# A change to a kernel

A Trainium2 kernel in raw Bass. Each change is traced through the code before it is run; then its result is given, and at the end why.

## The inputs

From the reference program:

~~~python
D_MODEL = 1024
BATCH = 1
SEQ = 1024
DEPTH = 2
GRID_W = 64
CTX_LEN = 256
MIX_WIDTH = D_MODEL
F_GROUPS = 4
F_CH = MIX_WIDTH // 2 // F_GROUPS
F_WIDTH = F_GROUPS * F_CH
H_DIFF = 4
DH = MIX_WIDTH // 2 // H_DIFF // 2
DV = 2 * DH
QK_WIDTH = H_DIFF * 2 * DH
ATT_WIDTH = H_DIFF * DV
F0 = 0
Q0 = F0 + F_WIDTH
K0 = Q0 + QK_WIDTH
V0 = K0 + QK_WIDTH
G0 = V0 + ATT_WIDTH
EVEN_IN = G0 + MIX_WIDTH
CONV_WIDTH = MIX_WIDTH
CONV_K = 3
ODD_IN = 4 * CONV_WIDTH
N_EVEN = (DEPTH + 1) // 2
N_ODD = DEPTH // 2
ROPE_BASE = 10000.0
Q_BLOCK = 128
EPS = 1e-6
ATTN_SCALE = DH ** -0.5
DEPTH_2 = 1
D_RG = D_MODEL
RG_BLOCK_W = 256
RG_BLOCKS = D_RG // RG_BLOCK_W
CONV_W = 4
RG_C = 8.0
HG_EXPAND = 128
HG_HEADS = D_MODEL // HG_EXPAND
HG_DK = HG_EXPAND
HG_DV = D_MODEL // HG_HEADS
HG_CHUNK = 32
F_MIN = 1e-30
D_FF = 4 * D_MODEL
NORM_EPS = 1e-6
SPLIT_SIZES = (D_RG, D_RG, HG_HEADS * HG_DK, HG_HEADS * HG_DK, HG_HEADS * HG_DV, HG_HEADS * HG_DV, D_MODEL, D_MODEL)
def setup_inputs(seed=0):
    out = dict(first_inputs(seed))
    for name, value in second_inputs(seed + 1).items():
        if name != "x":
            out[name + "_2"] = value
    return out
def setup_inputs(seed=0):
    import zlib
    import numpy as np
    out = dict(_drawn_inputs(seed))
    spreads = {}
    factors = {'even_q_norm': 8.0,
     'even_k_norm': 8.0,
     'even_lambda_q1': 8.0,
     'even_lambda_q2': 3.228,
     'even_subln': 6.681,
     'norm_mix_2': 7.257,
     'b_r_2': 45.131,
     'b_i_2': 35.306,
     'hg_norm_2': 24.88,
     'norm_mlp_2': 18.59,
     'norm_final_2': 7.419,
     'conv_b_2': 6.322}
    for name, (base, spread) in spreads.items():
        noise = np.random.default_rng([zlib.crc32(name.encode()), seed]).standard_normal(out[name].shape)
        drawn = base * np.exp(spread * noise) if base else spread * noise
        out[name] = __import__('jax').numpy.asarray(drawn.astype(out[name].dtype))
    for name, factor in factors.items():
        out[name] = (out[name] * factor).astype(out[name].dtype)
    return out
~~~

## The kernel

This version passes the check below. Parts that the changes do not touch are left out, as marked.

~~~python
import concourse.bass as bass
from concourse import mybir
import numpy as np
F32 = mybir.dt.float32
F32R = mybir.dt.float32r
I32 = mybir.dt.int32
ALU = mybir.AluOpType
ACT = mybir.ActivationFunctionType
AX = mybir.AxisListType
P = 128
D = 1024
N = 1024
NC = 256
NK = NC + N
KT = D // P
# ... lines 16 to 92 left out
def build(nc, I, out_dram):
    names = {}
    def sem(name):
        if name not in names:
            names[name] = nc.alloc_semaphore(name)
        return names[name]
# ... lines 99 to 104 left out
    Wraw = at("Wraw", 64 * KB, [2, KT, P])
    Whi = at("Whi", 72 * KB, [2, KT, P], F32R)
    Wlo = at("Wlo", 80 * KB, [2, KT, P], F32R)
# ... lines 108 to 134 left out
    X = at("X", x0, [KT, N])
# ... lines 136 to 165 left out
    kT = at("kT", x0 + 16 * KB, [HEADS, NK])
    vT = at("vT", x0 + 36 * KB, [10, 4 * P])
    s0 = x0 + 56 * KB
    qsq = at("qsq", s0, [NK])
    qR = at("qR", s0 + 5 * KB, [NK])
# ... lines 171 to 173 left out
    kraw = at("kraw", x0 + 46 * KB, [2, NK])
    qzs = at("qzs", y0 + 28 * KB, [N])
    exp0 = [at(f"exp0{s}", off, [NK]) for s, off in enumerate((16 * KB, 21 * KB, 26 * KB))]
    exp1 = [at(f"exp1{s}", off, [NK]) for s, off in enumerate((48 * KB, 53 * KB))]
    kh = [at(f"kh{h}", off, [NK], F32R) for h, off in enumerate((32 * KB, 37 * KB, 42 * KB, 58 * KB))]
    kl = at("kl", x0 + 16 * KB, [HEADS, NK], F32R)
    obig = at("obig", x0 + 56 * KB, [32, 2 * DH])
    probT = at("probT", x0 + 72 * KB, [2, 10, P])
    early = [[at(f"early{b}{m}", x0 + off, [NK]) for m, off in enumerate(pair)]
# ... lines 183 to 186 left out
    acol = at("acol", x0 + 82 * KB, [3, 16])
    ocol = at("ocol", x0 + 82 * KB + 256, [96])
    osc = at("osc", t0, [2, 4, P])
    S0, S1, PT, OUT = 0, NK, 2 * NK, 3 * NK
# ... lines 191 to 194 left out
    def rows_in(b):
        return bank(4, P) if b in (BLOCKS - 3, BLOCKS - 2) else PS[:, OUT:OUT + P]
# ... lines 197 to 243 left out
    qsqh = at("qsqh", low, [NK], F32R)
    qsql = at("qsql", low + 5 * KB, [NK], F32R)
# ... lines 246 to 253 left out
    PS = nc.alloc_psum_tensor("PS", [P, 4096], F32)
    def acc(s):
        return PS[:, s * 1024:(s + 1) * 1024]
    def bank(b, n=512, off=0):
        return PS[:, b * 512 + off:b * 512 + off + n]
    w_loaded = [sem("w_loaded0"), sem("w_loaded1")]
    hi_ready, lo_ready = sem("hi_ready"), sem("lo_ready")
# ... lines 261 to 299 left out
    CONV_SLOT = (0, 12, 8, 4)
# ... lines 301 to 304 left out
    def conv_raw(g):
        return (Wraw2, Wraw)[g % 2]
# ... lines 307 to 317 left out
    def raw_of(n):
        return (Wraw2, Wraw)[n % 4 // 2][:, n % 2, :, :]
# ... lines 320 to 327 left out
    def down_acc(o):
        return PS[:, 2048 * (1 - o // 2 % 2) + 1024 * (o % 2):2048 * (1 - o // 2 % 2) + 1024 * (o % 2) + 1024]
# ... lines 330 to 337 left out
    def last_acc(n):
        return PS[:, 2048 + 1024 * n:3072 + 1024 * n] if n < 2 else bank(4 + (n - 2) % 4)
# ... lines 340 to 363 left out
    def sp_program(sp):
        def unit_from(u, slot, dst, src):
            need = sp.snap(u + 1)
            sp.wait_ge(sem("rows_cleared"), 1)
            sp.wait_ge(lo_ready, need)
            sp.dma_start(dst, src).then_inc(w_loaded[slot], 16)
        def unit_at(u, col, m):
            sp.wait_ge(lo_ready, u + 1)
            sp.dma_start(Wraw[:, u % 2, :, :], m[:, :, col:col + P]).then_inc(w_loaded[u % 2], 16)
        def units(phase, n_iter, cols, m):
            n = len(cols)
            with sp.Fori(1, n_iter + 1) as i:
                for j, (off, step) in enumerate(cols):
                    col = sp.snap(i * step + (off - step))
                    unit_from(i * n + (BASE[phase] + j - n), j % 2, Wraw[:, j % 2, :, :], m[:, :, bass.ds(col, P)])
# ... lines 379 to 381 left out
        for h in range(2):
            c = slice(h * 512, h * 512 + 512)
            for j in range(4):
                sp.dma_start(X[:, 2 * j:2 * j + 2, c], xk[:, 2 * j:2 * j + 2, c]).then_inc(sem(f"slot_loaded{4 * h + j}"), 16)
# ... lines 386 to 413 left out
        sp.wait_ge(sem("s0_psum"), 3 * BLOCKS)
        sp.wait_ge(sem("s1_psum"), 3 * BLOCKS)
        for h in range(2):
            c = slice(h * 512, h * 512 + 512)
            sp.dma_start(X[:, :, c], xk[:, :, c]).then_inc(sem("x_back"), 16)
# ... lines 419 to 421 left out
        def conv_loads(g):
            if g == 1:
                sp.wait_ge(lo_ready, BASE["oi"] + 3 + 3)
# ... lines 425 to 431 left out
        for k in (0, 4):
            sp.dma_start(x_kept[:, k:k + 4, :], X[:, k:k + 4, :]).then_inc(sem("stored"), 16)
        for g in range(1, CONV_PAIRS):
            conv_loads(g)
        sp.wait_ge(sem("part_lo"), 7 * (CONV_PAIRS - 1))
        for n in range(2):
            u = BASE["oo"] + n
            sp.dma_start(conv_raw(CONV_PAIRS)[:, n, :, :], squares["oo"][:, :, n * P:n * P + P]).then_inc(w_loaded[u % 2], 16)
        sp.wait_ge(sem("stored"), 32)
        for j in (0, 2, 1, 3):
            if j == 1:
                unit_at(BASE["oo"] + 2, 2 * P, squares["oo"])
            sp.wait_ge(sem("yo_lo"), max(Y_ORDER.index(2 * j), Y_ORDER.index(2 * j + 1)) + 1)
            sp.dma_start(X[:, 2 * j:2 * j + 2, :], x_kept[:, 2 * j:2 * j + 2, :]).then_inc(sem(f"piece_loaded{j}"), 16)
        projection_weights(BASE["oo"], squares["oo"], 3)
        with sp.Fori(0, 4) as i:
            for j, off in enumerate([0, 128, 1024, 1152, None, None, 6144, 6272]):
                u = i * 8 + (BASE["rg"] + j)
                if off is None:
                    blk = sp.snap(i * 1)
                    m = (w_r, w_i)[j - 4]
                    unit_from(u, j % 2, Wraw[:, j % 2, 0:4, :].rearrange("p (k m) c -> p k (m c)", k=2),
                              m[:, bass.ds(blk, 1), :, :].rearrange("p b k m -> p (b k) m"))
                else:
                    col = sp.snap(i * 256 + off)
                    unit_from(u, j % 2, Wraw[:, j % 2, :, :], w_in2[:, :, bass.ds(col, P)])
        with sp.Fori(0, 4) as i:
            for j in range(10):
                col = sp.snap(i * 256 + ((2048, 3072, 4096, 5120, 7168)[j % 5] + 128 * (j // 5)))
                unit_from(i * 10 + (BASE["hg"] + j), j % 2, Wraw[:, j % 2, :, :], w_in2[:, :, bass.ds(col, P)])
        projection_weights(BASE["ho"], squares["ho"])
        for u in range(FIRST):
            unit_at(UP + u, u * P, w_up)
        def raw_load(n, dst, rows):
            sp.dma_start(dst, rows).then_inc(sem(f"slot_loaded{n % 4}"), 16)
        def pair_loads(g):
            n = pair_load(g)
            for u in range(2):
                sp.wait_ge(sem("part_lo"), CONV_PRODUCTS + down_event(g // 2 - 1, 2 * (g % 2) + u) + 1)
                col = (FIRST + 2 * g + u) * P
                raw_load(n + u, raw_of(n + u), w_up[:, :, col:col + P])
        def down_loads(c):
            for d in range(4):
                if c >= 0:
                    sp.wait_ge(sem("part_lo"), CONV_PRODUCTS + block_event(7 * (2 * c + d // 2) + A22) + 1)
                elif d >= 2:
                    sp.wait_ge(lo_ready, UP + 3 + d)
                n, t = down_load(c, d), FIRST + 4 * c
                raw_load(n, raw_of(n).rearrange("p (k a) m -> p k (a m)", k=4), w_down[:, t:t + 4, 256 * d:256 * d + 256])
        down_loads(-1)
        for g in range(PAIRS):
            pair_loads(g)
            if g % 2 and g < 12:
                down_loads(g // 2)
        for n in range(14):
            if n < 2:
                sp.wait_ge(sem("part_lo"), CONV_PRODUCTS + block_event(7 * (PAIRS - 2) + A22) + 1)
            elif n < 4:
                sp.wait_ge(sem("part_lo"), CONV_PRODUCTS + block_event(7 * (PAIRS - 1) + A22) + 1)
            else:
                sp.wait_ge(sem("part_lo"), CONV_PRODUCTS + last_event(n - 4) + 1)
            o = n if n < 8 else n - 6
            raw_load(last_load(n), raw_of(last_load(n))[:, 0:4, :], w_down[:, 28:32, o * P:o * P + P])
        ok = out_dram.rearrange("p (k n) -> p k n", k=KT)
        for h in range(2):
            c = slice(h * 512, h * 512 + 512)
            for a, b in ((0, 2), (2, 4), (4, 6), (6, 7), (7, 8)) if h else ((0, 2), (2, 4), (4, 6), (6, 8)):
                sp.wait_ge(sem("out_ready"), 8 * h + b)
                sp.dma_start(ok[:, a:b, c], X[:, a:b, c]).then_inc(sem("stored"), 16)
        sp.wait_ge(sem("stored"), 32 + 16 * 9)
    def pool_program(pool):
        def split(u, slot, tiles=KT):
            pool.wait_ge(hi_ready, u + 1)
            pool.tensor_tensor(Wlo[:, slot, 0:tiles, :], Wraw[:, slot, 0:tiles, :],
                               Whi[:, slot, 0:tiles, :].bitcast(F32), ALU.subtract).then_inc(lo_ready, 1)
        def splits(a, b):
            with pool.Fori(0, (b - a) // 2) as i:
                for s in range(2):
                    split(i * 2 + (a + s), (a + s) % 2)
        def split_by_halves(u, slot):
            pool.wait_ge(sem("hi_half"), HALVED.index(u) + 1)
            pool.tensor_tensor(Wlo[:, slot, 0:4, :], Wraw[:, slot, 0:4, :], Whi[:, slot, 0:4, :].bitcast(F32),
                               ALU.subtract).then_inc(sem("lo_half"), 1)
            pool.wait_ge(hi_ready, u + 1)
            pool.tensor_tensor(Wlo[:, slot, 4:8, :], Wraw[:, slot, 4:8, :], Whi[:, slot, 4:8, :].bitcast(F32),
                               ALU.subtract).then_inc(lo_ready, 1)
        pool.sem_inc(lo_ready, 2)
        splits(0, 2)
        split_by_halves(2, 0)
        split(3, 1)
        def add_rotated(c):
            pool.wait_ge(sem("rows_made"), KT + c + 1)
            dst, off = (qT, 0) if c < 4 else (kT, NC)
            pool.tensor_tensor(dst[:, c % 4, off:off + N], qz[:, :], qzs[:, :], ALU.add).then_inc(sem("rows_ready"), 1)
        split(4, 0)
        split(5, 1)
        for c in range(8):
            pool.wait_ge(sem("qsq_ready"), c + 1)
            n = N if c < 4 else NK
            pool.tensor_tensor(qsql[:, 0:n], qsq[:, 0:n], qsqh[:, 0:n].bitcast(F32), ALU.subtract).then_inc(sem("kl_ready"), 1)
            if c < 4:
                split(6 + c, c % 2)
            if c:
                add_rotated(c - 1)
            if c >= 4:
                split(6 + c, c % 2)
        add_rotated(7)
        splits(14, BASE["eo"])
        split(BASE["eo"], 0)
        pool.wait_ge(sem("ada_summed"), 32)
        pool.wait_ge(acc_ready, LAST_GATE + 3)
        def scores_done(b):
            pool.wait_ge(sem("s0_psum"), 3 * (b + 1))
            pool.wait_ge(sem("s1_psum"), 3 * (b + 1))
        def keys_split(h):
            scores_done(h)
            pool.tensor_copy(kh[h][:, :], kT[:, h, :])
            pool.drain()
            pool.tensor_tensor(kl[:, h, :], kT[:, h, :], kh[h][:, :].bitcast(F32), ALU.subtract).then_inc(sem("kl_ready"), 1)
        def block_query(b):
            q = qT[:, b % HEADS, (b // HEADS) * P:(b // HEADS + 1) * P]
            if b >= 6:
                scores_done(b - 2)
            pool.tensor_copy(qh[:, b % 2, :], q)
            pool.drain()
            pool.tensor_tensor(ql[:, b % 2, :], q, qh[:, b % 2, :].bitcast(F32), ALU.subtract).then_inc(sem("rows_ready"), 1)
        for b in range(HEADS, BLOCKS):
            if b < 2 * HEADS:
                keys_split(b - HEADS)
            block_query(b)
            if b == 8:
                split(BASE["eo"] + 1, 1)
            if 9 <= b < 17:
                k = (b - 9) // 2
                if b % 2:
                    pool.tensor_copy(Hh[:, k, :], Y[:, k, :])
                    pool.drain()
                else:
                    pool.tensor_tensor(Bh[:, k, :], Y[:, k, :], Hh[:, k, :].bitcast(F32), ALU.subtract).then_inc(sem("yf_split"), 1)
        split_by_halves(BASE["eo"] + 2, 0)
        split(BASE["eo"] + 3, 1)
        splits(BASE["eo"] + 4, BASE["oi"] + 2)
        def conv_token_low():
            pool.wait_ge(sem("t_ready"), 8)
            for k in range(4):
                pool.wait_ge(sem("t_hi"), k + 1)
                pool.tensor_tensor(Ol[:, k, :], Of[:, k, :], Oh[:, k, :].bitcast(F32), ALU.subtract).then_inc(sem("t_lo"), 1)
        def conv_low(p, raw):
            pool.wait_ge(sem("part_hi"), p + 1)
            pool.tensor_tensor(part_of(Wlo, conv_place(p)), raw, part_of(Whi, conv_place(p)).bitcast(F32), ALU.subtract).then_inc(sem("part_lo"), 1)
        def conv_first_sums(g):
            top, bot = conv_raw(g)[:, 0, :, :], conv_raw(g)[:, 1, :, :]
            pool.wait_ge(sem(f"slot_loaded{4 + g % 2}"), 16 + 32 * (g // 2 + 1))
            pool.tensor_tensor(S3[:, :, :], top[:, 0:4, :], bot[:, 0:4, :], ALU.subtract).then_inc(sem("s_ready"), 1)
            pool.tensor_tensor(bot[:, 0:4, :], bot[:, 0:4, :], bot[:, 4:8, :], ALU.add).then_inc(sem("s_ready"), 1)
        def conv_pair(g):
# ... lines 588 to 592 left out
            pool.tensor_tensor(top[:, 0:4, :], bot[:, 0:4, :], top[:, 0:4, :], ALU.subtract).then_inc(sem("s_ready"), 1)
            pool.drain()
            conv_low(7 * g + A12, top[:, 4:8, :])
            pool.tensor_tensor(top[:, 4:8, :], top[:, 4:8, :], top[:, 0:4, :], ALU.subtract).then_inc(sem("s_ready"), 1)
# ... lines 597 to 609 left out
        for n in range(2):
            pool.wait_ge(hi_ready, BASE["oo"] + n + 1)
            pool.tensor_tensor(Wlo[:, n, :, :], conv_raw(CONV_PAIRS)[:, n, :, :], Whi[:, n, :, :].bitcast(F32), ALU.subtract).then_inc(lo_ready, 1)
# ... lines 613 to 625 left out
        sub, add = ALU.subtract, ALU.add
        def part_low(p, raw):
            pool.wait_ge(sem("part_hi"), CONV_PRODUCTS + block_event(p) + 1)
            pool.tensor_tensor(part_of(Wlo, block_place(p)), raw, part_of(Whi, block_place(p)).bitcast(F32), sub).then_inc(sem("part_lo"), 1)
# ... lines 630 to 661 left out
        def down_low(c, d):
            pool.wait_ge(sem("part_hi"), CONV_PRODUCTS + down_event(c, d) + 1)
            pool.tensor_tensor(slot_of(Wlo, down_place(c, d)), raw_of(down_load(c, d)),
                               slot_of(Whi, down_place(c, d)).bitcast(F32), sub).then_inc(sem("part_lo"), 1)
# ... lines 666 to 676 left out
        for n in range(14):
            pool.wait_ge(sem("part_hi"), CONV_PRODUCTS + last_event(n) + 1)
            pool.tensor_tensor(part_of(Wlo, last_place(n)), raw_of(last_load(n))[:, 0:4, :],
                               part_of(Whi, last_place(n)).bitcast(F32), sub).then_inc(sem("part_lo"), 1)
    gate = lambda l: 24 * l + 16
    COPY, IDN, SQRT, SQUARE = ACT.Copy, ACT.Identity, ACT.Sqrt, ACT.Square
    def act_program(act):
        def split(u, slot, load, tiles=KT):
            act.wait_ge(w_loaded[slot], load)
            act.wait_ge(acc_ready, u + 1)
            if isinstance(u, int) and u in HALVED:
                act.activation(Whi[:, slot, 0:4, :], Wraw[:, slot, 0:4, :], COPY).then_inc(sem("hi_half"), 1)
                act.activation(Whi[:, slot, 4:8, :], Wraw[:, slot, 4:8, :], COPY).then_inc(hi_ready, 1)
                return
            act.activation(Whi[:, slot, 0:tiles, :], Wraw[:, slot, 0:tiles, :], COPY).then_inc(hi_ready, 1)
        def split_next(i, n, b, tiles=KT):
            b += 1
            if b < UNITS:
                split(i * n + b, b % 2, i * (8 * n) + 16 * (b // 2 + 1), tiles)
        def projection(i, base, shift):
            sqs, sacc = norm_rows(i)
            def square(n):
# ... lines 699 to 704 left out
                if n == 0:
                    act.activation(sacc[:, :, :].rearrange("p h n -> p (h n)"), X[:, 0, :], SQUARE).then_inc(sem("sq_ready"), 1)
                elif n == 1:
                    act.activation(sqs[:, :, :].rearrange("p h n -> p (h n)"), X[:, 1, :], SQUARE).then_inc(sem("sq_ready"), 1)
                else:
                    act.activation(sqs[:, n % 2, :], X[:, k, h * 512:h * 512 + 512], SQUARE).then_inc(sem("sq_ready"), 1)
# ... lines 711 to 742 left out
        for n in range(2 * KT):
# ... lines 744 to 747 left out
            act.activation(xsq[:, n % 12, :], X[:, k, h * 512:h * 512 + 512], SQUARE).then_inc(sem("xsq_ready"), 1)
# ... lines 749 to 752 left out
        def rows_out(j):
            act.wait_ge(sem("ada_psum"), 2 * j + 2)
            act.activation(mrow[:, :, :], PS[:, 6 * 512:8 * 512].rearrange("p (t n) -> p t n", t=2)[:, :, 0:256], COPY).then_inc(sem("m_copied"), 1)
# ... lines 756 to 782 left out
        def context_modulate(tiles):
            for k in tiles:
# ... lines 785 to 804 left out
        def qk_square(c):
# ... lines 806 to 814 left out
            if c >= 4:
                act.activation(qsqh[:, N:NK], bank(6, NC), SQUARE)
                act.activation(qsq[:, N:NK], bank(6, NC), SQUARE)
# ... lines 818 to 820 left out
            if c >= 4:
                act.activation(kraw[:, c % 2, N:NK], bank(6, NC), COPY).then_inc(sem("ctx_free"), 1)
            act.activation((qraw if c < 4 else kraw)[:, c % 2, 0:N], acc(u % 2), COPY).then_inc(acc_free[u % 2], 1)
            split_next(0, 2, u + 1)
        def qk_root(c):
# ... lines 826 to 828 left out
            if c >= 4:
                act.activation(qR[:, N:NK], bank(7, NC), SQRT, bias=EPSC, scale=1.0 / DH)
            act.drain().then_inc(sem("qroot"), 1)
        def v_copy(c):
# ... lines 833 to 839 left out
            act.activation(qsq[:, N:NK], bank(6, NC), COPY)
# ... lines 841 to 884 left out
        def exps(b):
            for m in range(2):
                act.wait_ge(sem("negmax"), 2 * b + m + 1)
                if b >= 4 and m:
                    act.wait_ge(sem("weights_ready"), b - 1)
                act.activation(weights_of(b, m)[:, :], PS[:, (S0, S1)[m]:(S0, S1)[m] + NK], ACT.Exp,
                               bias=acol[:, b % 3, 5 + m:6 + m], accum_out=acol[:, b % 3, 7 + m:8 + m]).then_inc(sem("exp_ready"), 1)
        def weights_out(b):
# ... lines 893 to 895 left out
            act.activation(probT[:, b % 2, :, :].rearrange("p t n -> p (t n)"), PS[:, PT:PT + NK], COPY).then_inc(sem("pt_ready"), 1)
        def output_out(b):
            act.wait_ge(sem("o_psum"), b + 1)
            act.activation(obig[:, b, :], rows_in(b), IDN, scale=acol[:, b % 3, 9:10])
            act.activation(osq[:, b % 2, :], rows_in(b), SQUARE, scale=acol[:, b % 3, 9:10],
# ... lines 901 to 937 left out
        def conv_token_high(i):
            for k in range(4):
                act.wait_ge(sem("t_ready"), (1 + k, 5 + k, 8, 9 + k)[i])
                slot = CONV_SLOT[i] + k
                act.activation(Oh[:, slot, :], Of[:, slot, :], COPY).then_inc(sem("t_hi"), 1)
        def conv_high(p):
# ... lines 944 to 955 left out
            act.activation(part_of(Whi, conv_place(p)), made, COPY).then_inc(sem("part_hi"), 1)
# ... lines 957 to 972 left out
        def split_behind_pairs(n):
# ... lines 974 to 976 left out
            act.activation(Whi[:, n, :, :], conv_raw(CONV_PAIRS)[:, n, :, :], COPY).then_inc(hi_ready, 1)
# ... lines 978 to 1146 left out
        def block_high(p):
# ... lines 1148 to 1161 left out
            act.activation(part_of(Whi, block_place(p)), made, COPY).then_inc(sem("part_hi"), 1)
        def down_high(c, d):
# ... lines 1164 to 1171 left out
            act.activation(slot_of(Whi, down_place(c, d)), raw_of(n), COPY).then_inc(sem("part_hi"), 1)
        def last_high(n):
# ... lines 1174 to 1178 left out
            act.activation(part_of(Whi, last_place(n)), raw_of(last_load(n))[:, 0:4, :], COPY).then_inc(sem("part_hi"), 1)
# ... lines 1180 to 1225 left out
    def dve_program(dve):
        stt, tt, ts = dve.scalar_tensor_tensor, dve.tensor_tensor, dve.tensor_scalar
        def projection(i, base, add_to, gain, shift):
# ... lines 1229 to 1231 left out
            def residual(n):
                if i == 3:
                    dve.wait_ge(sem("last_ready"), n + 1)
                    k, c = (n if n < 8 else n - 6), slice(0, 1024) if n < 2 else slice(0, 512) if n < 8 else slice(512, 1024)
                    add_to(X[:, k, c], last_acc(n)[:, 0:c.stop - c.start], k).then_inc(sem("last_free"), 1)
# ... lines 1237 to 1239 left out
                if n < 2:
                    if i == 1:
                        dve.wait_ge(sem(f"piece_loaded{n // 2}"), 128)
                    add_to(X[:, n, :], acc(u % 2), n).then_inc(acc_free[u % 2], 1)
                else:
# ... lines 1245 to 1247 left out
                    add_to(X[:, k, h * 512:h * 512 + 512], acc(u % 2)[:, 0:512], k).then_inc(acc_free[u % 2], 1)
# ... lines 1249 to 1263 left out
            def scaled(h, k):
                c = slice(h * 512, h * 512 + 512)
                if i == 3:
                    stt(X[:, k, c], X[:, k, c], gain(k), sum_bank(3, h), ALU.mult, ALU.mult).then_inc(sem("out_ready"), 1)
                else:
                    made = made_rows(i, h, k)
                    stt(made, X[:, k, c], gain(k), sum_bank(i, h), ALU.mult, ALU.mult).then_inc(sem("tn_ready"), 1)
            def low(h, k):
# ... lines 1272 to 1274 left out
                stt(L[:, k, c], made, shift(k), H[:, k, c].bitcast(F32), ALU.add, ALU.subtract).then_inc(sem("norm_lo"), 1)
# ... lines 1276 to 1315 left out
        tt(small[:, 0:8], lbl, lbl, ALU.subtract).then_inc(sem("dve_setup"), 1)
# ... lines 1317 to 1340 left out
        def scaled_half(n):
            k, c = n // 2, slice(n % 2 * 512, n % 2 * 512 + 512)
            stt(tnx[:, n % 4, :], X[:, k, c], A0[:, k:k + 1], Rx[:, c], ALU.mult, ALU.mult).then_inc(sem("x_tn"), 1)
        def low_half(n):
            k, c = n // 2, slice(n % 2 * 512, n % 2 * 512 + 512)
            dve.wait_ge(sem("x_hi"), n + 1)
            stt(Hl[:, k, c], tnx[:, n % 4, :], M[:, k, 0:1], Hh[:, k, c].bitcast(F32), ALU.add, ALU.subtract).then_inc(sem("x_lo"), 1)
# ... lines 1348 to 1400 left out
        tt(LB, sm, sm, ALU.subtract)
# ... lines 1402 to 1408 left out
        tt(NLAM, small[:, 9:10], small[:, 8:9], ALU.subtract)
# ... lines 1410 to 1412 left out
        def fold(g):
# ... lines 1414 to 1418 left out
            tt(fo[:, 0:513], head, tail, ALU.subtract)
# ... lines 1420 to 1422 left out
            tt(folds[:, 1, :], fe[:, 0:256], fe[:, 512:256:-1], ALU.subtract)
            tt(folds[:, 2, :], fo[:, 0:256], fo[:, 512:256:-1], ALU.subtract)
# ... lines 1425 to 1428 left out
        def fourier_out(g):
            ce, co = bank(6, 257), bank(7, 256)
            se, so = sines[:, 0, 1:256], sines[:, 1, :]
            dve.wait_ge(sem("sine_copied"), g + 1)
            tt(Y[:, g, 2:512:2], ce[:, 1:256], se, ALU.subtract)
            tt(Y[:, g, 1022:512:-2], ce[:, 1:256], se, ALU.add)
            tt(Y[:, g, 1:512:2], co, so, ALU.subtract)
            tt(Y[:, g, 1023:511:-2], co, so, ALU.add)
            dve.tensor_copy(Y[:, g, 0:513:512], ce[:, 0:257:256])
            dve.drain().then_inc(sem("fourier_out"), 1)
        def context_low(tiles):
            for k in tiles:
                dve.wait_ge(sem("c_hi"), k + 1)
                tt(Hcl[:, k, :], tnc[:, k % 2, :], Hch[:, k, :].bitcast(F32), ALU.subtract).then_inc(sem("rows_made"), 1)
        fold(0)
        dve.wait_ge(sem("c_root"), 1)
        dve.reciprocal(Rc[:, :], Rc[:, :])
        fold(1)
        for k in range(KT):
            tt(Xc[:, k, :], Xc[:, k, :], Rc[:, :], ALU.mult).then_inc(sem("c_scaled"), 1)
        context_low(range(4))
        fold(2)
        context_low(range(4, KT))
        fourier_out(0)
        fold(3)
        fourier_out(1)
        fourier_out(2)
        dve.wait_ge(sem("rope_loaded"), 16)
        for c in range(8):
            ph, n, dst, off = ("q", N, qT, 0) if c < 4 else ("k", NK, kT, NC)
            if c == 1:
                fourier_out(3)
            g = QG if ph == "q" else P1[:, COL1["even_k_norm"]:COL1["even_k_norm"] + 1]
            s, hd = c % 2, c % 4
            dve.wait_ge(sem("qroot"), c + 1)
            dve.wait_ge(acc_free[s], (BASE[ph] + hd) // 2 + 2)
            dve.reciprocal(qR[:, 0:n], qR[:, 0:n])
            dve.drain()
            if c:
                dve.wait_ge(sem("rows_ready"), c)
            stt(qz[:, :], (qraw if ph == "q" else kraw)[:, s, 0:N], g, qR[:, 0:N], ALU.mult, ALU.mult)
            if ph == "k":
                stt(kT[:, hd, 0:NC], kraw[:, s, N:NK], g, qR[:, N:NK], ALU.mult, ALU.mult)
            dve.drain().then_inc(sem("qR_free"), 1)
            dve.stream_shuffle(qzs[:, :], qz[:, :], SWAP16)
            dve.drain()
            tt(qz[:, :], qz[:, :], rope[:, 0, :], ALU.mult)
            tt(qzs[:, :], qzs[:, :], rope[:, 1, :], ALU.mult)
            dve.drain().then_inc(sem("rows_made"), 1)
        with dve.Fori(0, 2) as i:
            for s in range(2):
                h = dve.snap(i * 256 + s * 128)
                dve.wait_ge(sem("v_psum"), i * 2 + (s + 1))
                dve.tensor_copy(vT[:, 2:10, bass.ds(h, P)], bank(4, N).rearrange("p (t v) -> p t v", v=P))
                dve.tensor_copy(vT[:, 0:2, bass.ds(h, P)], bank(7, 2 * P).rearrange("p (t v) -> p t v", v=P))
                dve.drain().then_inc(sem("v_out"), 1)
        def ada_column(t):
            dve.wait_ge(*row_loaded(t))
            dve.tensor_tensor_reduce(adarow[t % ROWS][:, :], adarow[t % ROWS][:, :], crow[:, :], 1.0, 0.0, ALU.mult, ALU.add,
                                     accum_out=M[:, 16 + t, 0:1]).then_inc(sem("ada_summed"), 1)
        products_after = {7: 0, 13: 1, 19: 2, 26: 3}
        dve.wait_ge(sem("crow_ready"), 1)
        for t in range(32):
            ada_column(t)
            if t in products_after:
                u = products_after[t]
                evacuated(dve, 0, 2, BASE["g"] + u)
                tt(Y[:, u, :], Y[:, u, :], (qsq, qR)[u % 2][:, 0:N], ALU.mult).then_inc(sem("sg_free"), 1)
        dve.drain()
        tt(M[:, 16:48, 0], M[:, 16:48, 0], P1[:, COL1["ada_b"] + 16:COL1["ada_b"] + 48], ALU.add)
        dve.drain()
        stt(A1, M[:, 32:40, 0], 1.0, P1[:, COL1["norm_g"] + 8:COL1["norm_g"] + 16], ALU.add, ALU.mult)
        def shifts(b):
            s = b % 3
            dve.wait_ge(sem("s1_psum"), 3 * b + 1)
            if b == 0:
                dve.wait_ge(sem("s0_psum"), 3)
            dve.reduce_max(acol[:, s, 3:4], PS[:, S1:S1 + 256], AX.X).then_inc(sem("shared_read"), 1)
            for i in range(3):
                dve.wait_ge(sem("s0_psum"), 3 * b + i + 1)
                dve.reduce_max(acol[:, s, i:i + 1], bank(i, 512 if i < 2 else 256), AX.X)
            dve.drain()
            dve.tensor_reduce(acol[:, s, 5:6], acol[:, s, 0:3], AX.X, ALU.max, negate=True).then_inc(sem("negmax"), 1)
            dve.wait_ge(sem("s1_psum"), 3 * b + 3)
            dve.reduce_max(acol[:, s, 4:5], bank(3, N), AX.X)
            dve.drain()
            dve.tensor_reduce(acol[:, s, 6:7], acol[:, s, 3:5], AX.X, ALU.max, negate=True).then_inc(sem("negmax"), 1)
        def combine(b):
            s = b % 3
            dve.wait_ge(sem("exp_ready"), 2 * b + 2)
            if b >= 3:
                dve.wait_ge(sem("o_ready"), b - 2)
            dve.reciprocal(acol[:, s, 9:11], acol[:, s, 7:9])
            dve.drain()
            stt(acol[:, s, 11:12], acol[:, s, 7:8], acol[:, s, 10:11], NLAM, ALU.mult, ALU.mult)
            dve.drain()
            stt(weights_of(b, 0)[:, :], weights_of(b, 1)[:, :], acol[:, s, 11:12], weights_of(b, 0)[:, :], ALU.mult, ALU.add).then_inc(sem("weights_ready"), 1)
        for c in range(BLOCKS + 1):
            if c < BLOCKS:
                shifts(c)
            if c >= 1:
                combine(c - 1)
        def rows_inverse(h):
            dve.wait_ge(sem("oroot"), h + 1)
            dve.reciprocal(ocol[:, 64 + 16 * h:80 + 16 * h], ocol[:, 32 + 16 * h:48 + 16 * h])
            dve.drain()
        def rows_scaled(n):
            h, hd = n // HEADS, n % HEADS
            if n >= 2:
                dve.wait_ge(sem("oT_psum"), n - 1)
            tt(osc[:, n % 2, :, :], obig[:, 16 * h:16 * h + 16, :].rearrange("p (t a) v -> p t a v", a=HEADS)[:, :, hd, :],
               ocol[:, 64 + 16 * h:80 + 16 * h].rearrange("p (t a) -> p t a", a=HEADS)[:, :, hd:hd + 1].to_broadcast([P, 4, P]),
               ALU.mult).then_inc(sem("osc_ready"), 1)
        def y_of(n):
            return Y[:, 4 + n % HEADS, n // HEADS * 512:n // HEADS * 512 + 512]
        def gated_rows(n):
            dve.wait_ge(sem("oT_psum"), n + 1)
            stt(y_of(n), bank((5, 6, 4)[n % 3]), SUBG, y_of(n), ALU.mult, ALU.mult).then_inc(sem("y_raw"), 1)
        def rows_low(n):
            dve.wait_ge(sem("y_hi"), n + 1)
            hd, c = n % HEADS, slice(n // HEADS * 512, n // HEADS * 512 + 512)
            tt(Hl[:, 4 + hd, c], y_of(n), Hh[:, 4 + hd, c].bitcast(F32), ALU.subtract).then_inc(sem("y_lo"), 1)
        rows_inverse(0)
        rows_scaled(0)
        rows_scaled(1)
        gated_rows(0)
        rows_scaled(2)
        gated_rows(1)
        rows_scaled(3)
        gated_rows(2)
        dve.wait_ge(sem("gate_ready"), 1)
        gated_rows(3)
        rows_low(0)
        rows_low(1)
        rows_inverse(1)
        rows_scaled(4)
        rows_scaled(5)
        rows_low(2)
        rows_low(3)
        gated_rows(4)
        rows_scaled(6)
        gated_rows(5)
        rows_scaled(7)
        gated_rows(6)
        gated_rows(7)
        for n in range(4, 8):
            rows_low(n)
        dve.wait_ge(sem("x_back"), 32)
        def gated(layer):
            return lambda x, ps, k: stt(x, ps, M[:, gate(layer) + k, 0:1], x, ALU.mult, ALU.add)
        def plain(x, ps, k):
            return tt(x, x, ps, ALU.add)
        projection(0, BASE["eo"], gated(0), lambda k: A1[:, k:k + 1], lambda k: M[:, 24 + k, 0:1])
        def conv_token_low(i):
            for k in range(4):
                dve.wait_ge(sem("t_hi"), 4 * i + k + 1)
                slot = CONV_SLOT[i] + k
                tt(Ol[:, slot, :], Of[:, slot, :], Oh[:, slot, :].bitcast(F32), ALU.subtract).then_inc(sem("norm_lo"), 1)
        def taps(t):
# ... lines 1588 to 1599 left out
        def y_low_of(t):
            dve.wait_ge(sem("yo_hi"), Y_ORDER.index(t) + 1)
            tt(Hl[:, t, :], Yraw[:, t, :], Hh[:, t, :].bitcast(F32), ALU.subtract).then_inc(sem("yo_lo"), 1)
        b = BASE["oi"]
        tt(DSH, M[:, 28:32, 0], M[:, 24:28, 0], ALU.subtract)
        for k in range(4):
            tt(Of[:, k, :], Of[:, 8 + k, :], Of[:, k, :], ALU.subtract).then_inc(sem("t_ready"), 1)
        dve.drain()
        for k in range(4):
            stt(Of[:, 8 + k, :], Of[:, 12 + k, :], DSH[:, k:k + 1], Of[:, 8 + k, :], ALU.add, ALU.subtract)
        dve.drain()
        for k in range(4):
            stt(Of[:, 12 + k, :], Of[:, 12 + k, :], M[:, 28 + k, 0:1], Of[:, k, :], ALU.add, ALU.subtract).then_inc(sem("t_ready"), 1)
# ... lines 1613 to 1618 left out
        for k in range(4):
            stt(Of[:, 4 + k, :], Of[:, 4 + k, :], M[:, 28 + k, 0:1], Of[:, 12 + k, :], ALU.add, ALU.subtract).then_inc(sem("t_ready"), 1)
# ... lines 1621 to 1666 left out
        for i in range(4):
            b = BASE["rg"] + 8 * i
            for m in range(2):
# ... lines 1670 to 1680 left out
                tt(xcl[:, m, :], xc[:, m, :], xch[:, m, :].bitcast(F32), ALU.subtract).then_inc(sem("xcl_ready"), 1)
# ... lines 1682 to 1746 left out
        def row_sums(h):
            dve.wait_ge(sem("hosq"), h + 1)
            dve.tensor_reduce(hss, hg[:, :].rearrange("p (c v) -> p c v", v=P), AX.X, ALU.add).then_inc(sem("hossq"), 1)
# ... lines 1750 to 1765 left out
        def y_low(k):
            dve.wait_ge(sem("yh_hi"), k + 1)
            tt(Bl[:, k, :], Yr[:, k, :], Bh[:, k, :].bitcast(F32), ALU.subtract).then_inc(sem("yh_lo"), 1)
# ... lines 1769 to 1841 left out
        def first_half_again(slot, k):
            stt(Tf[:, slot, :], X[:, k, 0:512], gain2(k), sum_bank(2, 0), ALU.mult, ALU.mult)
        def difference(slot, a, b):
            tt(Tf[:, slot, :], Tf[:, a, :], Tf[:, b, :], ALU.subtract).then_inc(sem("t_ready"), 1)
        def squared(b, n):
            stt(cbuf[b][:, :], cbuf[b][:, :], 0.0, cbuf[b][:, :], ALU.max, ALU.mult).then_inc(sem("usq_ready"), 1)
        def u_low(b, tiles, n):
            dve.wait_ge(sem("uh_ready"), n)
            tt(tiles[1], cbuf[b][:, :], tiles[0].bitcast(F32), ALU.subtract).then_inc(sem("ul_ready"), 1)
# ... lines 1851 to 1869 left out
        def down_out(n):
            o = n % 8
            dve.wait_ge(sem("down_psum"), n + 1)
            tt(X[:, o, :], X[:, o, :], down_acc(o), ALU.add).then_inc(sem("down_out"), 1)
# ... lines 1874 to 1881 left out
        for k in range(4):
            tt(Tf[:, 8 + k, :], Tf[:, 4 + k, :], Tf[:, 8 + k, :], ALU.subtract)
# ... lines 1884 to 1906 left out
    def pe_program(pe):
        mm = pe.matmul
        def claim(u):
            if u in HALVED:
                pe.wait_ge(sem("lo_half"), HALVED.index(u) + 1)
            else:
                pe.wait_ge(lo_ready, u + 3)
            pe.wait_ge(acc_free[u % 2], u // 2 + 1)
        def triple(u, k, out, rhs, c):
            if u in HALVED and k == 4:
                pe.wait_ge(lo_ready, u + 3)
            hi, lo = rhs[0], rhs[2 if k < 4 and len(rhs) == 3 else 1]
            mm(out, Whi[:, u % 2, k, :], hi[:, k, c], start=(k == 0), stop=False)
            mm(out, Whi[:, u % 2, k, :], lo[:, k, c], start=False, stop=False)
            return mm(out, Wlo[:, u % 2, k, :], hi[:, k, c], start=False, stop=(k == KT - 1))
# ... lines 1922 to 1935 left out
        def quad(u, ks, rhs, wait, halves=(0, 1)):
# ... lines 1937 to 2024 left out
        def first_products(k, h):
            pe.wait_ge(sem("x_lo"), 2 * k + h + 1)
            c = slice(h * 512, h * 512 + 512)
            for u in range(2):
                if k == 0 and h == 0:
                    pe.wait_ge(lo_ready, u + 3)
                    pe.wait_ge(sem("act_setup"), 5)
                mm(acc(u)[:, c], Whi[:, u, k, :], Hh[:, k, c], start=(k == 0), stop=False)
                mm(acc(u)[:, c], Whi[:, u, k, :], Hl[:, k, c], start=False, stop=False)
                last = mm(acc(u)[:, c], Wlo[:, u, k, :], Hh[:, k, c], start=False, stop=(k == KT - 1))
# ... lines 2035 to 2088 left out
        def qk_sum(c):
# ... lines 2090 to 2092 left out
            for part in (qsqh, qsql):
# ... lines 2094 to 2098 left out
                if c >= 4:
                    ins = mm(bank(7, NC), blocksr[:, :], part[:, N:NK], start=first, stop=not first)
            ins.then_inc(sem("qssq"), 1)
        def context(u):
            s = u % 2
            for k in range(KT):
                mm(bank(6, NC), Whi[:, s, k, :], Hch[:, k, :], start=(k == 0), stop=False)
                mm(bank(6, NC), Whi[:, s, k, :], Hcl[:, k, :], start=False, stop=False)
                last = mm(bank(6, NC), Wlo[:, s, k, :], Hch[:, k, :], start=False, stop=(k == KT - 1))
# ... lines 2108 to 2116 left out
        half(2, 0)
        chan_dft(0)
        half(2, 1).then_inc(acc_ready, 1)
        chan_dft(1)
        half(3, 0)
        pe.wait_ge(sem("tok_loaded"), 16)
        token_dft(0)
        half(3, 1).then_inc(acc_ready, 1)
        chan_dft(2)
        half(4, 0)
        token_dft(1)
        half(4, 1).then_inc(acc_ready, 1)
        chan_dft(3)
        half(5, 0)
        token_dft(2)
        pe.wait_ge(sem("hi_copied"), GROUPS)
        qk_sum(0)
        half(5, 1).then_inc(acc_ready, 1)
        token_dft(3)
        for c in range(2, 4):
            half(BASE["q"] + c, 0)
            qk_sum(c - 1)
            half(BASE["q"] + c, 1).then_inc(acc_ready, 1)
        pe.wait_ge(sem("fourier_out"), GROUPS)
        for c in range(4):
            half(BASE["k"] + c, 0)
            qk_sum(c + 3)
            half(BASE["k"] + c, 1)
            pe.wait_ge(sem("ctx_free"), c + 1)
            context(BASE["k"] + c).then_inc(acc_ready, 1)
        for c in range(4):
            half(BASE["v"] + c, 0)
            if c == 0:
                qk_sum(7)
            else:
                if c == 1:
                    pe.wait_ge(sem("qroot"), 8)
                v_turn(c - 1)
            half(BASE["v"] + c, 1)
            if c == 0:
                pe.wait_ge(sem("ctx_free"), 5)
            context(BASE["v"] + c).then_inc(acc_ready, 1)
        half(BASE["g"], 0)
        v_turn(3)
        half(BASE["g"], 1).then_inc(acc_ready, 1)
        for n in range(12):
            u = BASE["g"] + 1 + n // 2
            last = half(u, n % 2)
            if n % 2:
                last.then_inc(acc_ready, 1)
        pe.wait_ge(sem("v_out"), 5)
        def late_gate(h):
            if h == 0:
                pe.wait_ge(lo_ready, LAST_GATE + 3)
            c = slice(h * 512, h * 512 + 512)
            for k in range(KT):
                last = triple(LAST_GATE, k, bank(5 + h), (Hh, Hl), c)
            if h:
                last.then_inc(acc_ready, 1)
        def scores(b):
            s, h = b % 2, b % HEADS
            if b == 0:
                evacuated(pe, 0, 2, LAST_GATE - 2)
                evacuated(pe, 0, 2, LAST_GATE - 1)
            if b < HEADS:
                pe.wait_ge(sem("rows_ready"), 8)
                terms = ((qT[:, h, 0:P], kT[:, h, :]),)
            else:
                terms = ((qh[:, s, :], kh[h][:, :]), (ql[:, s, :], kh[h][:, :]), (qh[:, s, :], kl[:, h, :]))
                pe.wait_ge(sem("rows_ready"), 8 + b - HEADS + 1)
                pe.wait_ge(sem("kl_ready"), 8 + min(b - HEADS + 1, HEADS))
            if b:
                pe.wait_ge(sem("exp_ready"), 2 * b)
            end = len(terms) - 1
            for i, (k1, w1, k0, w0) in enumerate(((0, 256, 0, 512), (256, 512, 512, 512), (768, 512, 1024, 256))):
                for n, (q, k) in enumerate(terms):
                    one = mm(PS[:, S1 + k1:S1 + k1 + w1], q[64:128], k[64:128, k1:k1 + w1], start=(n == 0), stop=(n == end))
                    if i == 2 and n == 0:
                        pe.wait_ge(sem("shared_read" if b else "s1_psum"), b + 1)
                    zero = mm(PS[:, S0 + k0:S0 + k0 + w0], q[0:64], k[0:64, k0:k0 + w0], start=(n == 0), stop=(n == end))
                one.then_inc(sem("s1_psum"), 1)
                zero.then_inc(sem("s0_psum"), 1)
        def turn(b):
            pe.wait_ge(sem("weights_ready"), b + 1)
            if b == 0:
                evacuated(pe, 0, 2, LAST_GATE)
            if b:
                pe.wait_ge(sem("pt_ready"), b)
            if 2 <= b < BLOCKS - 1:
                pe.wait_ge(sem("o_ready"), b - 1)
            for t in range(10):
                ins = pe.transpose(PS[:, PT + t * P:PT + (t + 1) * P], weights_of(b, 0)[:, t * P:(t + 1) * P], ident)
            ins.then_inc(sem("pt_psum"), 1)
        def output(b):
            h = b % HEADS
            pe.wait_ge(sem("pt_ready"), b + 1)
            if b == BLOCKS - 2:
                pe.wait_ge(sem("o_ready"), b)
            for t in range(10):
                ins = mm(rows_in(b), probT[:, b % 2, t, :], vT[:, t, h * P:(h + 1) * P], start=(t == 0), stop=(t == 9))
            ins.then_inc(sem("o_psum"), 1)
        def rows_turn(n):
            pe.wait_ge(sem("osc_ready"), n + 1)
            if n == 0:
                pe.wait_ge(sem("pt_ready"), BLOCKS)
            if n == 2:
                pe.wait_ge(sem("o_ready"), BLOCKS - 1)
            if n >= 3:
                pe.wait_ge(sem("y_raw"), n - 2)
            for t in range(4):
                ins = pe.transpose(bank((5, 6, 4)[n % 3], P, t * P), osc[:, n % 2, t, :], ident)
            ins.then_inc(sem("oT_psum"), 1)
        for c in range(BLOCKS):
            scores(c)
            if c < 2:
                late_gate(c)
            if c >= 2:
                turn(c - 2)
            if c >= 3:
                output(c - 3)
        def even_wait(h, k):
            if k < 4:
                pe.wait_ge(sem("yf_split"), k + 1)
                pe.wait_ge(sem("exp_ready"), 2 * BLOCKS)
            else:
                pe.wait_ge(sem("y_lo"), 4 * h + k - 3)
        e0, A, B = BASE["eo"], range(4), range(4, 8)
        even = (Hh, Hl, Bh)
        quad(e0, A, even, even_wait, (0,))
        turn(30)
        output(29)
        turn(31)
        output(30)
        rows_turn(0)
        rows_turn(1)
        output(31)
        rows_turn(2)
        rows_turn(3)
        quad(e0, A, even, even_wait, (1,))
        quad(e0 + 1, A, even, even_wait, (0,))
        rows_turn(4)
        rows_turn(5)
        quad(e0 + 1, A, even, even_wait, (1,))
        rows_turn(6)
        rows_turn(7)
        quad(e0, B, even, even_wait, (0,))
        quad(e0 + 1, B, even, even_wait, (0,))
        quad(e0, B, even, even_wait, (1,))
        quad(e0 + 1, B, even, even_wait, (1,))
        by_halves(0, e0, even)
        PRODUCT_BANK = (3, 0, 1, 3, 1, 3, 2)
        def three(out, place, w, hi, lo, first, last, onto=False):
            mm(out, place(Whi, w), hi, start=first, stop=False, skip_group_check=onto)
            mm(out, place(Whi, w), lo, start=False, stop=False, skip_group_check=onto)
            return mm(out, place(Wlo, w), hi, start=False, stop=last, skip_group_check=onto)
        def conv_block(i, k):
# ... lines 2273 to 2275 left out
            slot = CONV_SLOT[{2: 0, 3: 1, 5: 2, 6: 3}[i]] + k
            return Oh[:, slot, :], Ol[:, slot, :]
# ... lines 2278 to 2312 left out
        for i in range(4):
            b = BASE["rg"] + 8 * i
            for j in range(0 if i else 2, 8):
# ... lines 2316 to 2319 left out
                slot = j % 2
# ... lines 2321 to 2323 left out
                for m in (1, 0):
                    for h in range(2):
                        c = slice(h * 512, h * 512 + 512)
                        out = (acc(slot) if m == 0 else bank(4 + 2 * slot, N))[:, c]
                        for k in range(2):
                            w = 2 * k + m
                            mm(out, Whi[:, slot, w, :], xch[:, k, c], start=(k == 0), stop=False)
                            mm(out, Whi[:, slot, w, :], xcl[:, k, c], start=False, stop=False)
                            last = mm(out, Wlo[:, slot, w, :], xch[:, k, c], start=False, stop=(k == 1))
# ... lines 2333 to 2435 left out
        def y_products(u, W, y, k, ready, stop=False):
            pe.wait_ge(sem(ready), k + 1)
            for h in range(2):
                c = slice(h * 512, h * 512 + 512)
                ins = mm(acc(u % 2)[:, c], W[:, u % 2, k, :], y[:, k, c], start=(k == 0 and W is Whi and y is Bh), stop=stop)
            return ins
        def highs(u, *ks):
            for k in ks:
                y_products(u, Whi, Bh, k, "yh_hi")
        def weights_lows(u, *ks):
            for k in ks:
                y_products(u, Wlo, Bh, k, "yh_hi")
        def lows(*ks):
            for k in ks:
                for u in (o0, o0 + 1):
                    y_products(u, Whi, Bl, k, "yh_lo")
# ... lines 2452 to 2468 left out
        pe.wait_ge(lo_ready, o0 + 4)
# ... lines 2470 to 2479 left out
        for u in (o0, o0 + 1):
            y_products(u, Whi, Bl, 7, "yh_lo", stop=True).then_inc(acc_ready, 1)
        by_halves(2, o0, (Bh, Bl))
        opening(2, BASE["mlp"], (Hh, Hl))
        for u in (UP + 2, UP + 3):
            if u == UP + 2:
                pe.wait_ge(sem("lo_half"), HALVED.index(u) + 1)
            else:
                pe.wait_ge(lo_ready, u + 3)
# ... lines 2489 to 2643 left out
~~~

## The check

Each version is built for the chip and then run in the instruction-level simulator with its race detector on. The run must end, and the outputs must be finite and agree with the reference within bounds. A version can fail by a data race, a semaphore race, a deadlock, NaN or inf, wrong values, a read of memory that it has not written, or a refusal by the build. The simulator fills memory that was never written with NaN and refuses most reads of bytes that still belong to an earlier tile.

## Change 1, to the kernel above

~~~diff
--- before.py
+++ after.py
@@ -1500,19 +1500,13 @@
         stt(A1, M[:, 32:40, 0], 1.0, P1[:, COL1["norm_g"] + 8:COL1["norm_g"] + 16], ALU.add, ALU.mult)
         def shifts(b):
             s = b % 3
-            dve.wait_ge(sem("s1_psum"), 3 * b + 1)
-            if b == 0:
-                dve.wait_ge(sem("s0_psum"), 3)
-            dve.reduce_max(acol[:, s, 3:4], PS[:, S1:S1 + 256], AX.X).then_inc(sem("shared_read"), 1)
             for i in range(3):
                 dve.wait_ge(sem("s0_psum"), 3 * b + i + 1)
                 dve.reduce_max(acol[:, s, i:i + 1], bank(i, 512 if i < 2 else 256), AX.X)
             dve.drain()
             dve.tensor_reduce(acol[:, s, 5:6], acol[:, s, 0:3], AX.X, ALU.max, negate=True).then_inc(sem("negmax"), 1)
             dve.wait_ge(sem("s1_psum"), 3 * b + 3)
-            dve.reduce_max(acol[:, s, 4:5], bank(3, N), AX.X)
-            dve.drain()
-            dve.tensor_reduce(acol[:, s, 6:7], acol[:, s, 3:5], AX.X, ALU.max, negate=True).then_inc(sem("negmax"), 1)
+            dve.tensor_reduce(acol[:, s, 6:7], PS[:, S1:S1 + NK], AX.X, ALU.max, negate=True).then_inc(sem("negmax"), 1)
         def combine(b):
             s = b % 3
             dve.wait_ge(sem("exp_ready"), 2 * b + 2)
@@ -2186,14 +2180,16 @@
                 pe.wait_ge(sem("rows_ready"), 8 + b - HEADS + 1)
                 pe.wait_ge(sem("kl_ready"), 8 + min(b - HEADS + 1, HEADS))
             if b:
-                pe.wait_ge(sem("exp_ready"), 2 * b)
+                pe.wait_ge(sem("exp_ready"), 2 * b - 1)
             end = len(terms) - 1
             for i, (k1, w1, k0, w0) in enumerate(((0, 256, 0, 512), (256, 512, 512, 512), (768, 512, 1024, 256))):
                 for n, (q, k) in enumerate(terms):
+                    if i == 2 and n == 0:
+                        pe.wait_ge(sem("s1_psum"), 3 * b + 1)
+                    zero = mm(PS[:, S0 + k0:S0 + k0 + w0], q[0:64], k[0:64, k0:k0 + w0], start=(n == 0), stop=(n == end))
+                    if b and i == 0 and n == 0:
+                        pe.wait_ge(sem("exp_ready"), 2 * b)
                     one = mm(PS[:, S1 + k1:S1 + k1 + w1], q[64:128], k[64:128, k1:k1 + w1], start=(n == 0), stop=(n == end))
-                    if i == 2 and n == 0:
-                        pe.wait_ge(sem("shared_read" if b else "s1_psum"), b + 1)
-                    zero = mm(PS[:, S0 + k0:S0 + k0 + w0], q[0:64], k[0:64, k0:k0 + w0], start=(n == 0), stop=(n == end))
                 one.then_inc(sem("s1_psum"), 1)
                 zero.then_inc(sem("s0_psum"), 1)
         def turn(b):
~~~

### Trace

1. Hunks in order.
   - DVE `shifts`, first part: removes the waits on `s1_psum` 3b+1 and (b = 0) `s0_psum` 3, the early `reduce_max` of `PS[:, S1:S1 + 256]` into `acol[:, s, 3:4]`, and its increment of `shared_read`.
   - DVE `shifts`, tail: replaces `reduce_max` of `bank(3, N)`, a drain and a two-column reduce by one negated `tensor_reduce` over `PS[:, S1:S1 + NK]` into `acol[:, s, 6:7]`.
   - PE `scores`: opening wait falls from `exp_ready` 2b to 2b-1; `zero` now precedes `one`; `exp_ready` 2b is awaited after the first `zero`; the wait before the third `zero` becomes `s1_psum` 3b+1.

2. Geometry. `S0, S1, PT, OUT = 0, NK, 2 * NK, 3 * NK` gives 0, 1280, 2560, 3840 in fp32 columns, 512 per bank. S0 covers 0–1279: banks 0, 1 and the left half of bank 2 (1024–1279). S1 covers 1280–2559: the right half of bank 2 (1280–1535), bank 3 and bank 4. PT covers banks 5, 6 and half of 7. Bank 2 is the only bank shared by S0 and S1.

3. PE order for one block. i = 0: `zero` to bank 0, `one` to bank 2 right. i = 1: `zero` to bank 1, `one` to bank 3. i = 2: `zero` to bank 2 left, `one` to bank 4. For b ≥ 4 there are three terms; for b < 4 one term with start and stop both true.
   Does `start` of one group harm another in bank 2? The i = 0 `one` group finishes its three terms before the i = 2 `zero` group starts, so clearing the bank's written-bits at i = 2 leaves finished data alone. The increments remain on the last term of each group: `one.then_inc` and `zero.then_inc` act on the instructions held in those names.

4. Can PE block on itself? At i = 2, n = 0 it waits for `s1_psum` 3b+1. The i = 0 `one` of the same block provides that count: 1 for b = 0, 16 for b = 5, 94 for b = 31. That increment belongs to an instruction already issued ahead of the wait, so the wait is met. The two `exp_ready` waits depend on block b-1 only: for b = 1 they are 1 and 2; for b = 5, 9 and 10; for b = 31, 61 and 62. ACT's `exps(b-1)` needs `negmax` 2b-1 and 2b, supplied by `shifts(b-1)` from completed scores. No cycle follows.

5. Does the early `zero` overwrite live data? With `exp_ready` 2b-1, the m = 0 exponential of b-1 has completed, so ACT has finished S0. DVE's S0 maxima were finished earlier, since that exponential waited for their `negmax`. Only `zero` at i = 0, n = 0 precedes the second wait, and it touches bank 0. Meanwhile ACT's m = 1 and DVE's S1 reduction use banks 2–4. The `one` to bank 2 follows `exp_ready` 2b, and m = 1 itself followed the S1 reduction through `negmax`. This relaxation holds.

6. Does DVE read bank 2 while PE writes it within a block? The S0 loop reaches `bank(2, 256)` only after `s0_psum` 3b+3, hence after the last `zero` in bank 2; PE then has only bank 4 left. The S1 reduction waits for `s1_psum` 3b+3. For b = 0, 16 and 31 these are 3, 51 and 96. No PE write meets a DVE read here.

7. Operand and scratch check. The new reduction takes one PSUM input of 1280 fp32 columns and writes a `[P, 1]` SBUF column. The removed line already spanned two banks, and ACT reads the same 1280 columns in `exps`. VectorE may read PSUM. Columns 3 and 4 of `acol` now go unwritten; the printed consumers read 0:3, 5, 6, 7:9, 9:11 and 11, so no NaN enters there. Column 6 for slot s is reused three blocks later, after its exponential was counted.

8. Does the removed early read carry another duty? In the earlier code the DVE order was: bank 2 right, then banks 0, 1, 2 left, then `negmax` 2b+1, then `bank(3, N)`, banks 3 and 4 only. So while ACT ran m = 0 over `PS[:, 0:1280]` (banks 0–2), DVE was confined to banks 3 and 4. Now trace the new order at b = 0. DVE emits `negmax` 1 with the S0 reduction; ACT's m = 0 starts on
   `act.wait_ge(sem("negmax"), 2 * b + m + 1)`
   and reads columns 0–1279, bank 2 left included. DVE then waits only for `s1_psum` 3, which is met by PE alone, and reads 1280–2559, beginning in bank 2 right.

9. Is there any edge between these two reads? DVE's wait names `s1_psum`, incremented only by PE; it does not name `exp_ready`. ACT's m = 0 waits for `negmax` 2b+1, which the S0 reduction gives, not the S1 reduction that gives 2b+2. PE supplies none either: its scores for block b are finished. So the two instructions can run at the same time on bank 2, all partitions and thus all four quadrants. At b = 16 it is `negmax` 33 against `s1_psum` 51; at b = 31, 63 against 96: the same picture in each of the 32 blocks.

10. Are two reads of disjoint columns harmless? They would be as ordinary data: no byte is written. In PSUM the rule is per bank. The Trainium skill's PSUM page states that ScalarE and VectorE accessing one bank × quadrant together raise `PSUM_COLLISION`, a read with a read included and disjoint columns included, and that software must guard by bank. The page's measured cases used overlapping streams; a same-cycle hit here depends on timing, since DVE starts in bank 2 while ACT ends there. A check on whole instructions needs no such hit: both are released within moments of each other and each runs 1280 elements, so their spans overlap unless `s1_psum` 3b+3 is very late. PE issues the last `one` group directly behind the last `zero`, so it is not late against a DVE reduction of bank 2 and another small reduce.

11. Remaining places. `rows_in` puts outputs 29 and 30 into bank 4; `output(29)` stands after `turn(30)`, which waits for `weights_ready` 31, and `combine(30)` follows `shifts(31)` on DVE, so the new reduction is not later than the old one there. `exps` m = 1 of block b reads bank 2 after `negmax` 2b+2; the next DVE touch of bank 2 needs scores of b+1, which need `exp_ready` 2b+2. `scores_done` on the Pool queue uses the totals 3(b+1), unchanged. `shared_read` has no remaining user in the printed lines; omitted lines cannot be judged.

12. Weighing. Arithmetic, waits, accumulation groups and operands hold. One fault stands: DVE's S1 reduction and ACT's S0 exponential share bank 2 with no order between them, first met at b = 0 and repeated per block. The doubt is whether the race detector counts two readers of a bank as a conflict; if it does not, values would be right and the version would pass. The forecast is a PSUM bank conflict.

Verdict before the run: it fails with a data race (chance of passing: 27 in 100).

### Result

The version failed with a data race.

~~~text
PsumBankConflict: PSUM bank conflict (core 0): Activation READ(PS) and the earlier DVE READ(PS) both use PSUM bank 2, partitions 0-31, and nothing orders them: the earlier instruction is DVE instruction #291 and engine Activation is only synchronized with DVE instructions through #290.
Prior Instruction I-5528 : DVE TensorReduce wait:S[s1_psum]>=3 out=[dt.float32@acol_116_set+6:[[48, 128], [1, 1]]] in=[dt.float32@PS_set+1280:[[4096, 128], [1, 1280]]] op=AluOpType.max axis=AxisListType.X negate=True  update:S[negmax]++1
Current Instruction I-2406 : ACT Activation wait:S[negmax]>=1 out=[dt.float32@early00_109_set:[[1280, 128], [1, 1280]], dt.float32@acol_116_set+7:[[48, 128], [1, 1]]] in=[dt.float32@PS_set:[[4096, 128], [1, 1280]], dt.float32@acol_116_set+5:[[48, 128], [1, 1]], 1, 0] func=ActivationFunctionType.Exp  update:S[exp_ready]++1
~~~

## Trying a fix

Step 9 found it: `negmax` 1 releases ACT's first exponential, while DVE's reduction at column 1280 waits only for `s1_psum` 3, sharing bank 2. A repair needs an edge between them; ACT waiting for the reduction's own count leaves both merged reads and PE's relaxed waits intact.

~~~diff
--- before.py
+++ after.py
@@ -885,5 +885,5 @@
         def exps(b):
             for m in range(2):
-                act.wait_ge(sem("negmax"), 2 * b + m + 1)
+                act.wait_ge(sem("negmax"), 2 * b + 2)
                 if b >= 4 and m:
                     act.wait_ge(sem("weights_ready"), b - 1)
~~~

The count 2b+2 is given by the S1 reduction itself, so both exponentials of a block follow every DVE read of its scores. `shifts(b)` needs only PE counts, and PE needs `exp_ready` of block b-1, so no cycle arises. The next `negmax` needs scores released by `exp_ready` 2b+1, after this wait. A remaining use of `shared_read`, or a conflict hidden behind the first one, is the main risk and looks small. Chance of passing: 88 in 100.

The patched version passed the check.

The pass bears out the missing order and leaves no second fault; the patched version was not run on a chip. The patch cures the fault with one edge. It gives up the overlap of the first exponential with the S1 reduction, banks 3 and 4 included, but keeps the single reduction and PE's early `zero`. A wait for `exp_ready` 2b+1 before DVE's S1 reduction would supply order too, untried.

## Why change 1 failed

The message objects that the two reads use PSUM bank 2, partitions 0-31, and nothing orders them; by the Trainium skill's PSUM page, ScalarE and VectorE reads of one bank and quadrant collide, disjoint columns included, when they meet in a cycle. Before the change, the early `reduce_max` of `PS[:, S1:S1 + 256]` stood ahead of the first `negmax`, and `bank(3, N)` was all DVE read afterwards.

On a chip, DVE begins in bank 2 while ACT ends there, so whether this pair would meet is unclear; not run.

The trace in hindsight. The forecast was right, with the right cause. Steps 8 and 9 decided it, and their numbers hold when recounted: 33 against 51 and 63 against 96. The timing argument in step 10, "it is not late", was an estimate that the finding did not need: the message objects to missing order, not to measured overlap. The doubt in step 12, whether two readers of a bank count, is settled by the message. Step 5's relaxed `exp_ready` wait first stands in block 1 and was not passed in the failing run, which stopped at block 0's first exponential; the patched version keeps it and passed all 32 blocks. That pass also settles step 11's open point: nothing left out hangs on the removed `shared_read` increment.

To carry over. When separate PSUM reductions are merged into one, list for each bank of the merged range every engine that touches it in the same quadrants, readers of other columns included, and check that semaphores order each pair of accesses from different engines. A read that looks oddly early may be there to clear a shared bank before another engine is released.
